# A change to a kernel

A Trainium2 kernel in raw Bass for eight cores. Each change is traced through the code before it is run; then its result is given, and at the end why.

## The inputs

From the reference program:

~~~python
D_MODEL = 1024
BATCH = 32
SEQ = 256
DEPTH = 2
DEC_BATCH = 2
DEC_SEQ = 4096
PAST_LEN = 256
GRID_W = 64
N_MIXERS = 2
N_ATTN_LAYERS = (DEPTH + N_MIXERS - 1) // N_MIXERS
N_CONV_LAYERS = DEPTH // N_MIXERS
HEAD_DIM = 64
N_HEADS = D_MODEL // HEAD_DIM
N_KV_HEADS = 4
GROUP = N_HEADS // N_KV_HEADS
WINDOW = 128
BLOCK = 128
ROPE_THETA = 10000.0
CONV_WIDTH = 31
CONV_PAD = (CONV_WIDTH - 1) // 2
D_FF = 4 * D_MODEL
N_MOD = 6
DN_ALPHA = (2.0 * DEPTH) ** 0.25
DN_BETA = (8.0 * DEPTH) ** -0.25
LN_EPS = 1e-5
NEG_INF = -1e30
ATTN_SCALE = HEAD_DIM ** -0.5
def setup_inputs(seed: int = 0) -> dict:
    key = jax.random.key(seed)
    ks = jax.random.split(key, 32)
    f32 = jnp.float32
    D = D_MODEL
    nrm = lambda k, shape, s: jax.random.normal(k, shape, f32) * s
    w_q_k = nrm(ks[0], (N_ATTN_LAYERS, D, (N_HEADS + N_KV_HEADS) * HEAD_DIM), D ** -0.5)
    w_v = nrm(ks[1], (N_ATTN_LAYERS, D, N_KV_HEADS * HEAD_DIM), DN_BETA * D ** -0.5)
    return {
        "x_prompt": nrm(ks[2], (BATCH, SEQ, D), 1.0),
        "x_sample": nrm(ks[3], (DEC_BATCH, DEC_SEQ, D), 1.0),
        "cache_k": nrm(ks[4], (DEC_BATCH, N_ATTN_LAYERS, PAST_LEN, N_KV_HEADS, HEAD_DIM), 1.0),
        "cache_v": nrm(ks[5], (DEC_BATCH, N_ATTN_LAYERS, PAST_LEN, N_KV_HEADS, HEAD_DIM), DN_BETA),
        "c": nrm(ks[6], (DEC_BATCH, D), 1.0),
        "c_ctx": nrm(ks[7], (D,), 1.0),
        "ada_w": nrm(ks[8], (DEPTH, D, N_MOD * D), 0.5 * D ** -0.5),
        "ada_b": nrm(ks[9], (DEPTH, N_MOD * D), 0.02),
        "attn_w_qkv": jnp.concatenate([w_q_k, w_v], axis=-1),
        "attn_w_o": nrm(ks[10], (N_ATTN_LAYERS, D, D), DN_BETA * D ** -0.5),
        "attn_sink": nrm(ks[11], (N_ATTN_LAYERS, N_HEADS), 0.5),
        "conv_pw1_w": nrm(ks[12], (N_CONV_LAYERS, D, 2 * D), D ** -0.5),
        "conv_pw1_b": nrm(ks[13], (N_CONV_LAYERS, 2 * D), 0.02),
        "conv_dw_w": nrm(ks[14], (N_CONV_LAYERS, CONV_WIDTH, D), CONV_WIDTH ** -0.5),
        "conv_dw_b": nrm(ks[15], (N_CONV_LAYERS, D), 0.02),
        "conv_norm_g": 1.0 + nrm(ks[16], (N_CONV_LAYERS, D), 0.02),
        "conv_norm_b": nrm(ks[17], (N_CONV_LAYERS, D), 0.02),
        "conv_pw2_w": nrm(ks[18], (N_CONV_LAYERS, D, D), DN_BETA * D ** -0.5),
        "conv_pw2_b": nrm(ks[19], (N_CONV_LAYERS, D), 0.02),
        "ln1_g": 1.0 + nrm(ks[20], (DEPTH, D), 0.02),
        "ln1_b": nrm(ks[21], (DEPTH, D), 0.02),
        "mlp_w1": nrm(ks[22], (DEPTH, D, D_FF), D ** -0.5),
        "mlp_b1": nrm(ks[23], (DEPTH, D_FF), 0.02),
        "mlp_w2": nrm(ks[24], (DEPTH, D_FF, D), DN_BETA * D_FF ** -0.5),
        "mlp_b2": nrm(ks[25], (DEPTH, D), 0.02),
        "ln2_g": 1.0 + nrm(ks[26], (DEPTH, D), 0.02),
        "ln2_b": nrm(ks[27], (DEPTH, D), 0.02),
    }
~~~

## The kernel

This version passes the check below. Parts that the changes do not touch are left out, as marked.

~~~python
import numpy as np
import concourse.bass as bass
import concourse.mybir as mybir
from concourse.bass_utils import run_bass_kernel_spmd
F32 = mybir.dt.float32
BF16 = mybir.dt.bfloat16
AF = mybir.ActivationFunctionType
ALU = mybir.AluOpType
DTSZ = {F32: 4, BF16: 2}
D = 1024
ALPHA = 4.0 ** 0.25
EPS = 1e-5
SCALE = 0.125
VEC_SPECS = [("ada_b0", 48), ("ada_b1", 48), ("ln1_g0", 8), ("ln1_b0", 8), ("ln2_g0", 8), ("ln2_b0", 8),
             ("ln1_g1", 8), ("ln1_b1", 8), ("ln2_g1", 8), ("ln2_b1", 8), ("b1_0", 32), ("b1_1", 32),
             ("b2_0", 8), ("b2_1", 8), ("pw1_b", 16), ("dw_b", 8), ("cn_g", 8), ("cn_b", 8),
             ("pw2_b", 8), ("es", 8), ("valid", 2)]
VOFF = {}
_o = 0
for _n, _c in VEC_SPECS:
    VOFF[_n] = _o
    _o += _c
NVEC = _o
PIECES = ([f"ada{l}_{j}{h}" for l in range(2) for j in range(6) for h in "ab"] + ["kv", "wqa", "wqb", "woa", "wob"] +
          [f"w{i}_{l}_{f}{h}" for l in range(2) for i in (1, 2) for f in range(4) for h in "ab"] +
          ["pvala", "pvalb", "pgatea", "pgateb", "dg0", "dg1", "pw2a", "pw2b"])
PIDX = {n: i for i, n in enumerate(PIECES)}
class Signal:
    def __init__(self, nc, name, known):
        self.name, self.sem, self.known = name, nc.alloc_semaphore(name), known
        self.count, self.values = 0, {}
    def on(self, event, by=1):
        assert event not in self.values, (self.name, event)
        self.count += by
        self.values[event] = self.count
        return self.sem, by
    def at(self, event):
        return self.known[event] if self.known is not None else 1
class After:
    def __init__(self, engine):
        self.engine, self.passed = engine, {}
    def wait_ge(self, signal, event):
        value = signal.at(event)
        if self.passed.get(signal.name, 0) < value:
            self.passed[signal.name] = value
            self.engine.wait_ge(signal.sem, value)
class Banks:
    def __init__(self, known):
        self.freed, self.known, self.values = [()] * 8, known, {}
    def fill(self, pe_after, bank, group, *freed_by):
        for signal, event in self.freed[bank]:
            pe_after.wait_ge(signal, event)
        assert group not in self.values, group
        self.freed[bank] = freed_by
        self.values[group] = bank
        return bank
    def of(self, group):
        return self.known[group] if self.known is not None else 0
TILES = [[(0, 512), (512, 512)], [(0, 352), (352, 352), (704, 352)]]
OWN0 = [0, 16]
OWN = [[(0, 512), (512, 512)], [(16, 512), (528, 512)]]
NTOK = [1024, 1056]
SEGS = [[(s * 256, 256, s * 286 + 15) for s in range(4)], [(0, 1056, 0)]]
UCOLS = [4 * 286, 1056]
QBLOCKS = [(1, 0, 16, 112)] + [(n + 2, 16 + n * 128, 128, 0) for n in range(8)] + [(10, 1040, 16, 0)]
SWAP16 = [(i + 16) % 32 for i in range(32)]
def tiles(s, stage):
    if (s, stage) == (1, "mlp1"):
        return OWN[1] + [(528, 256), (784, 256)]
    return (OWN if stage in ("pw2", "mlp1") else TILES)[s]
def whole(t):
    return min(t, 1)
def attn_units(s):
    out = []
    if s == 0:
        for jp in range(2):
            for b in range(8):
                out.append((len(out), jp, [("blk", b // 2 * 2), ("blk", b // 2 * 2 + 1)], b * 128, 128, [None, None], 0))
    else:
        for jp in range(2):
            for (e, qcol, nqw, mq0) in QBLOCKS:
                masks = [2 if e == 2 else 0, 3 if e == 9 else 1, None, None, None]
                out.append((len(out), jp, [("blk", e - 1), ("blk", e + 1), ("blk", e), ("ctx", 0), ("ctx", 1)], qcol, nqw, masks, mq0))
    return out
UNITS = [attn_units(0), attn_units(1)]
KEYS = [[(u[0], i) for u in UNITS[s] for i in range(len(u[2]))] for s in range(2)]
PT_SLOTS = 4
TAP_PARTS = [range(6 * i, 6 * i + 6 if i < 4 else 31) for i in range(5)]
def glu_parts(s, a0, tw):
    out, x0 = [], a0
    while x0 < a0 + tw:
        for (c0, ln, u0) in SEGS[s]:
            if c0 <= x0 < c0 + ln:
                e = min(a0 + tw, c0 + ln)
                out.append((x0, e - x0, u0 + x0 - c0))
                x0 = e
                break
    return out
def hids(s, l, f, t, h):
    return [("hid", s, l, f, t, m) for m in range(4 * h, 4 * h + 4)]
def lins(s, stage, f, t, h):
    return [("lin", s, stage, f, t, m) for m in range(4 * h, 4 * h + 4)]
def linear(s, stage):
    return [x for t in range(len(tiles(s, stage))) for h in range(2) for x in lins(s, stage, 0, t, h)]
def mlp(s, l):
    nt = len((TILES, OWN)[l][s])
    blocks = []
    for f in range(4):
        by_tile = [(t, h) for t in range(nt) for h in range(2)]
        by_half = [(t, h) for h in range(2) for t in range(nt)]
        o = [x for t, h in (by_tile if f == 0 else by_half) for x in hids(s, l, f, t, h)]
        if (s, l, f) == (1, 1, 3):
            by_tile = [(t, h) for t in (0, 2, 3) for h in range(2)]
        o += [x for t, h in (by_tile if f == 3 else by_half) for x in lins(s, f"mlp{l}", f, t, h)]
        blocks.append(o)
    return blocks
def glu(s):
    return [("glu", s, t, m) for h in range(2) for t in range(len(TILES[s])) for m in range(4 * h, 4 * h + 4)]
def attn(s, first, per):
    plan, n = [], len(KEYS[s])
    for k in range(n + 2):
        at = first + k * per
        if k < n:
            plan.append((at, ("sc", s, k)))
        if 0 <= k - 2 < n:
            plan.append((at, ("pv", s, k - 2)))
            u, i = KEYS[s][k - 2]
            if i == len(UNITS[s][u][2]) - 1:
                plan.append((at, ("den", s, u)))
                plan.append((at + 0.95 * per, ("ao", s, u)))
    return plan
def norm(key, first, r1, r2, lag=2):
    plan = [(first + c * r1, ("sq", key, c)) for c in range(8)]
    plan += [(first + c * r1 + lag, ("st", key, c)) for c in range(8)]
    end = first + 7 * r1 + lag
    plan += [(end + 1, ("var", key)), (end + 2, ("rstd", key))]
    plan += [(end + 3 + p * 2 * r2, ("nrm", key, p)) for p in range(4)]
    plan += [(end + 3 + p * 2 * r2 + 2.2, ("use", key, p)) for p in range(4)]
    if key[1] in ("wo", "mlp0", "pw2"):
        plan += [(end + 3 + p * 2 * r2 + 3.6, ("res", key, p)) for p in range(4)]
    return plan
def merge(main, *plans):
    todo = sorted((x for p in plans for x in p), key=lambda x: x[0])
    out, i = [], 0
    for n, step in enumerate(main):
        while i < len(todo) and todo[i][0] <= n:
            out.append(todo[i][1])
            i += 1
        out.append(step)
    return out + [x for _, x in todo[i:]]
def after(main, step):
    return main.index(step) + 1
def conv_part(s, work, lead, gap, span, start):
    main, plan, at = [], [], 0
    def other(n):
        nonlocal at
        main.extend(work[at:at + n])
        at += n
    other(lead)
    for o in range(2):
        main.append(("sec", "T"))
        for g in range(2):
            for part in range(5):
                main.append(("tap", s, o, g, part))
                other(gap)
        main.append(("sec", "D"))
        plan += norm((s, "cn", o), start + len(main) + 1, 1, 1.2 if s == 0 else 1)
        other(span)
    return main, plan, work[at:]
def schedule():
    o = [("sec", "A")]
    o += [("ada", 0, j, h) for j in range(2) for h in range(2)] + [("coef0", 0), ("coef0", 1)]
    for t in range(2):
        o += [("prep0", 0, t)] + [("k", 0, t, m) for m in range(2)] + [("v", 0, b) for b in range(4 * t, 4 * t + 4)]
    for h in range(2):
        o += [("q", 0, t, m) for t in range(2) for m in range(4 * h, 4 * h + 4)] + [("prep0", 1, h)]
    o += [("prep0", 1, 2), ("preph",)]
    main = [("rk", "halo", m) for m in range(2)] + [("v", 1, b) for b in (0, 1, 10, 11)]
    main += [("rk", t, m) for t in range(3) for m in range(2)] + [("rq", t, m) for h in range(2) for t in range(3) for m in range(4 * h, 4 * h + 4)]
    adas = [(2 + 4 * i, ("ada", 0, 2 + i // 2, i % 2)) for i in range(8)]
    o += [("sec", "B")] + merge(main, attn(0, 1, 1.05), adas)
    o += [("gate0", 0), ("gate0", 1), ("coef", 1, 0), ("coef", 1, 1)]
    b0 = mlp(0, 0)
    main = linear(0, "wo") + [("v", 1, b) for b in range(2, 10)] + b0[0][:8] + [("idle",)] * 8 + b0[0][8:] + b0[1] + b0[2]
    plans = [norm((0, "wo", 0), 2, 1, 1), norm((0, "wo", 1), 16.5, 1, 1, 3.5)]
    plans += [attn(1, 24, 0.87), [(42, ("sec", "C2"))]]
    plans += [[(70 + 4 * i, ("ada", 1, i // 2, i % 2)) for i in range(6)] + [(95, ("coef", 2, 0)), (95, ("coef", 2, 1))]]
    o += [("sec", "C")] + merge(main, *plans)
    c0, b1 = mlp(1, 0), mlp(0, 1)
    main = linear(1, "wo") + b0[3] + c0[0]
    plans = [norm((1, "wo", t), after(main, ("lin", 1, "wo", 0, t, 0)) + 1, 1, 1) for t in range(3)]
    x = after(main, ("lin", 0, "mlp0", 3, 0, 0)) + 1
    plans += [norm((0, "mlp0", 0), x, 1, 1.3), norm((0, "mlp0", 1), x + 11, 1, 1.3)]
    x = after(main, ("hid", 1, 0, 0, 0, 0))
    plans += [[(x + 4 * i, ("ada", 1, 3 + i // 2, i % 2)) for i in range(6)] + [(x + 30, ("coef", 3, 0)), (x + 30, ("coef", 3, 1))]]
    main += glu(0)
    part, plan, rest = conv_part(0, c0[1] + c0[2] + c0[3], 12, 1, 23, len(main))
# ... lines 198 to 205 left out
    part, plan, rest = conv_part(1, b1[1] + b1[2] + b1[3], 8, 1, 16, len(main))
# ... lines 207 to 228 left out
        _, s, stage, f, t, m = step
        name = f"w2_{stage[3]}_{f}" if stage[:3] == "mlp" else stage
        return [f"{name}{'ab'[m // 4]}.{s}"]
    if kind == "glu":
        return [f"pgate{'ab'[step[3] // 4]}.{step[1]}", f"pval{'ab'[step[3] // 4]}.{step[1]}"]
    if kind == "tap":
        return [f"dg{step[3]}.{step[1]}"]
    return []
SLOTS = 5
def place_pieces(steps):
    order, last = [], {}
    for n, step in enumerate(steps):
        for p in pieces_of(step):
            if p not in last:
                order.append(p)
            last[p] = n
    free, slot, before, loads = [(-1, i, None) for i in range(SLOTS)], {}, {}, {}
    for p in order:
        free.sort(key=lambda x: x[:2])
        n, i, prev = free.pop(0)
        slot[p], before[p] = i, prev
        loads.setdefault(n, []).append(("load", p))
        free.append((last[p], i, p))
    out = list(loads.get(-1, []))
    for n, step in enumerate(steps):
        out.append(step)
        out += loads.get(n, [])
    return out, slot, before, {p: steps[n] for p, n in last.items()}
STEPS, SLOT, BEFORE, LAST_USE = place_pieces(schedule())
def build_program(known=None):
    nc = bass.Bass("TRN2", target_bir_lowering=False)
    dI = lambda n, s: nc.dram_tensor(n, s, F32, kind="ExternalInput").ap()
    dO = lambda n, s: nc.dram_tensor(n, s, F32, kind="ExternalOutput").ap()
    W = dI("W", [len(PIECES), 128, 8, 512])
# ... lines 263 to 274 left out
    kPo = dO("kP", [128, 2, 1024])
    vPo = dO("vP", [128, 8, 256])
    def sb(name, shape, dtype):
        return nc.alloc_sbuf_tensor(name, [128] + shape, dtype).ap()
    VEC = sb("VEC", [NVEC], F32)
    MODS = sb("MODS", [2, 48, 2], F32)
    COEF = sb("COEF", [4, 2, 5, 8], F32)
    CTMP = sb("CTMP", [8], F32)
    EPSC = sb("EPSC", [2], F32)
    CIN = sb("CIN", [8, 2], F32)
    SILUC = sb("SILUC", [8, 32], BF16)
    MEANW = sb("MEANW", [128], BF16)
    ONES = sb("ONES", [64], BF16)
    RING = [sb(f"RING{i}", [8, 512], BF16) for i in range(SLOTS)]
    RP = sb("RP", [2, 8, 512], F32)
    H = [sb("HP", [8, 1024], BF16), sb("HS", [8, 1056], BF16)]
    RS_BYTES, X_BYTES = 8 * 1056 * 4, 64 * 1024
    ARENA = sb("ARENA", [(RS_BYTES + X_BYTES) // 4], F32)
    ps = nc.alloc_psum_tensor("ps", [128, 8, 512], F32).ap()
    def view(at, shape, dtype):
        cnt = int(np.prod(shape))
        assert at % 4 == 0 and at + cnt * DTSZ[dtype] <= RS_BYTES + X_BYTES, at
        ap = ARENA[:, at // 4:(at + cnt * DTSZ[dtype] + 3) // 4]
        if dtype != F32:
            ap = ap.bitcast(dtype)[:, 0:cnt]
        if len(shape) > 1:
            names = " ".join(f"d{i}" for i in range(len(shape)))
            ap = ap.rearrange(f"p ({names}) -> p {names}", **{f"d{i}": n for i, n in enumerate(shape)})
        return ap
    RS = view(0, [8, 1056], F32)
    XT = view(0, [3, 8, 352], F32)
    X0 = RS_BYTES
    Q = [view(X0 + 32768, [8, 1024], BF16), view(0, [8, 1056], BF16)]
    KT = [view(X0 + 24576, [2, 1024], BF16), view(16896, [2, 1536], BF16)]
    VA = [view(X0 + 28672, [8, 4, 64], BF16), view(23040, [12, 4, 64], BF16)]
    KC, VC = view(29184, [2, 256], BF16), view(30208, [2, 4, 64], BF16)
    XH = view(X0, [8, 512], F32)
    PT = view(X0, [PT_SLOTS, 1024], BF16)
    DEN = view(X0 + 8192, [2, 512], F32)
    RT = [[view(X0 + 12288 + i * 2048, [512], F32) for i in range(2)], [view(31232, [352], F32), view(X0 + 61440, [352], F32)]]
    HT = [view(X0 + 12288 + i * 2048, [512], F32) for i in range(3)]
    UP = [view(X0, [8, UCOLS[s]], BF16) for s in range(2)]
    HH = view(X0 + 16384, [8, 512], BF16)
    KOUT, VOUT = view(X0 + 49152, [2, 1024], F32), view(X0 + 57344, [8, 256], F32)
    ROPE = view(X0 + 49152, [2, 1536], F32)
    ACC = view(X0 + 49152, [8, 512], F32)
    ADAT = view(X0 + 63488, [4, 32], F32)
    ZB = [view(X0 + 18432 + i * 1024, [512], BF16) for i in range(4)]
    ZQ = [view(X0 + 22528 + i * 1024, [512], BF16) for i in range(4)]
    SG = [view(X0 + 18432 + i * 2048, [512], F32) for i in range(2)]
    RSTD = [view(X0 + 26624 + i * 2048, [512], F32) for i in range(2)]
    MASKS = view(X0 + 47616, [4, 128], BF16)
    HID = [view(X0 + 30720, [8, NTOK[s]], BF16) for s in range(2)]
    def vcol(name, i=0):
        o = VOFF[name] + i
        return VEC[:, o:o + 1]
    def vrange(name, n):
        return VEC[:, VOFF[name]:VOFF[name] + n]
    def cf(sub, cond, k, c):
        return COEF[:, sub, cond, k, c:c + 1]
    def res(s, c, a0, tw):
        return RP[:, a0 // 512, c, 0:tw] if s == 0 else RS[:, c, a0:a0 + tw]
    def z_of(key, c):
        s, stage, t = key
        if stage == "cn":
            return ACC[:, c, :]
        a0, tw = tiles(s, stage)[t]
        return res(s, c, a0, tw)
    def width(key):
        return 512 if key[1] == "cn" else tiles(key[0], key[1])[key[2]][1]
    NEXT = {"wo": ("mlp0", 1), "mlp0": ("pw1", 2), "pw2": ("mlp1", 3)}
    KEY_ORDER = [x[1] for x in STEPS if x[0] == "sq" and x[2] == 0]
    KEY_NO = {key: n for n, key in enumerate(KEY_ORDER)}
    CHUNKS = [(x[1], x[2]) for x in STEPS if x[0] == "sq"]
    CHUNK_NO = {x: n for n, x in enumerate(CHUNKS)}
    SC_ORDER = [(x[1], x[2]) for x in STEPS if x[0] == "sc"]
    SC_NO = {x: n for n, x in enumerate(SC_ORDER)}
    DEN_ORDER = [(x[1], x[2]) for x in STEPS if x[0] == "den"]
    HT_ORDER = [x for x in STEPS if x[0] == "hid" and x[1:3] == (0, 0)]
    HT_NO = {x: n for n, x in enumerate(HT_ORDER)}
    GLUS = [x for x in STEPS if x[0] == "glu"]
    GLU_NO = {x: n for n, x in enumerate(GLUS)}
    ADAS = [x for x in STEPS if x[0] == "ada"]
    ROPES = [x for x in STEPS if x[0] in ("rk", "rq")]
    ROPE_BUF = {x: 0 if x[1] == "halo" else n % 2 for n, x in enumerate(ROPES)}
    ROPE_PREV = {x: next((y for y in reversed(ROPES[:n]) if ROPE_BUF[y] == ROPE_BUF[x]), None) for n, x in enumerate(ROPES)}
    made = {}
    def signal(name):
        made[name] = Signal(nc, name, known[0][name] if known else None)
        return made[name]
    vec_in, cond_in, mask_in, rope_in = signal("vec_in"), signal("cond_in"), signal("mask_in"), signal("rope_in")
    w_in = [signal(f"w_in{i}") for i in range(SLOTS)]
    xp_in, xs_in = [signal(f"xp_in{t}") for t in range(2)], [signal(f"xs_in{t}") for t in range(3)]
    xr_in, xh_in, kc_in, vc_in = signal("xr_in"), signal("xh_in"), signal("kc_in"), signal("vc_in")
    k_out, v_out = signal("k_out"), signal("v_out")
# ... lines 370 to 372 left out
    prep_h, prep_r = signal("prep_h"), signal("prep_r")
    ada_turned = signal("ada_turned")
    k_mm, v_mm, q_mm, rope_mm = signal("k_mm"), signal("v_mm"), signal("q_mm"), signal("rope_mm")
    k_set, v_set, q_set = signal("k_set"), signal("v_set"), signal("q_set")
    k_copy, v_copy = signal("k_copy"), signal("v_copy")
    rope_a, rope_b, rope_sin, rope_set = signal("rope_a"), signal("rope_b"), signal("rope_sin"), signal("rope_set")
    sc_mm, exp_set, masked, pv_mm = signal("sc_mm"), signal("exp_set"), signal("masked"), signal("pv_mm")
    den_set, den_ln, rec_set, ao_set = signal("den_set"), signal("den_ln"), signal("rec_set"), signal("ao_set")
# ... lines 381 to 387 left out
    DONE = {"ada": ada_mm, "k": k_mm, "v": v_mm, "q": q_mm, "rk": rope_mm, "rq": rope_mm, "lin": lin_mm, "hid": hid_mm,
            "glu": val_mm, "tap": tap_mm}
    def square_by_dve(step):
        _, s, l, f, t, m = step
        return s == 0 and l == 0
    def hid_ready(step):
        return (hid_d if square_by_dve(step) else hid_a), step
    def pe_program(pe):
# ... lines 396 to 404 left out
        def bank(kind):
            n[kind] += 1
            return section[kind][n[kind] % len(section[kind])]
        def weights(p):
            q.wait_ge(w_in[SLOT[p]], p)
            return RING[SLOT[p]]
        for step in STEPS:
# ... lines 412 to 424 left out
            elif kind == "k" and step[3] == 0:
# ... lines 426 to 432 left out
                for kc in range(8):
                    q.wait_ge(prep_h, (0, "qkv", t, kc))
                    for m, x in enumerate(keys):
                        i = pe.matmul(ps[:, kb[m], 0:tw], slot[:, kc, m * 128:(m + 1) * 128], H[0][:, kc, a0:a0 + tw], start=kc == 0, stop=kc == 7)
# ... lines 437 to 443 left out
            elif kind == "v" and step[1] == 1:
# ... lines 445 to 447 left out
                if blk in (0, 1, 10, 11):
                    q.wait_ge(prep_h, ("halo", 7))
                    src, c0 = HH, (0, 128, 256, 384)[(0, 1, 10, 11).index(blk)]
                else:
                    q.wait_ge(prep_h, (1, "qkv", 2, 7))
                    src, c0 = H[1], 16 + (blk - 2) * 128
                for kc in range(8):
                    i = pe.matmul(ps[:, b, 0:256], src[:, kc, c0:c0 + 128], slot[:, kc, 256:512], start=kc == 0, stop=kc == 7)
                i.then_inc(*v_mm.on(step))
            elif kind == "q":
# ... lines 458 to 461 left out
                for kc in range(8):
                    q.wait_ge(prep_h, (0, "qkv", t, kc))
                    i = pe.matmul(ps[:, b, 0:tw], slot[:, kc, m % 4 * 128:(m % 4 + 1) * 128], H[0][:, kc, a0:a0 + tw], start=kc == 0, stop=kc == 7)
                i.then_inc(*q_mm.on(step))
            elif kind in ("rk", "rq"):
# ... lines 467 to 470 left out
                for kc in range(8):
                    q.wait_ge(prep_h, ("halo", kc) if t == "halo" else (1, "qkv", t, kc))
                    i = pe.matmul(ps[:, b, 0:tw], slot[:, kc, m % 4 * 128:(m % 4 + 1) * 128], src[:, kc, a0:a0 + tw], start=kc == 0, stop=kc == 7)
                i.then_inc(*rope_mm.on(step))
            elif kind == "sc":
                _, s, k = step
                u, i = KEYS[s][k]
                _, jp, keys, qcol, nqw, masks, mq0 = UNITS[s][u]
                blk, e = keys[i]
                if s == 0:
                    q.wait_ge(k_set, ("k", 0, 1, 1))
                    q.wait_ge(q_set, ("q", 0, 1, 7))
                else:
                    q.wait_ge(rope_set, ("rq", 2, 7))
                    q.wait_ge(kc_in, "kc")
                for b in range(2):
                    banks.fill(q, b, step + (b,), (exp_set, step))
                for half in range(2):
                    rows = slice(64 * half, 64 * half + 64)
                    k_ap = KC[rows, jp, e * 128:(e + 1) * 128] if blk == "ctx" else KT[s][rows, jp, e * 128:(e + 1) * 128]
                    mm = pe.matmul(ps[:, half, 0:4 * nqw], k_ap, Q[s][rows, 4 * jp:4 * jp + 4, qcol:qcol + nqw], start=True, stop=True)
                mm.then_inc(*sc_mm.on(step))
            elif kind == "pv":
# ... lines 494 to 507 left out
                if masks[i] is None:
                    q.wait_ge(exp_set, ("sc", s, k))
                else:
                    q.wait_ge(masked, ("sc", s, k))
                p_ap = PT[:, SC_NO[(s, k)] % PT_SLOTS, 0:8 * nqw].rearrange("p (j n) -> p j n", j=2)
                for half in range(2):
# ... lines 514 to 518 left out
            elif kind == "lin":
# ... lines 520 to 525 left out
                for kc in range(8):
                    if stage == "wo":
                        q.wait_ge(ao_set, (s, len(UNITS[s]) - 1))
                    elif stage == "pw2":
                        q.wait_ge(swish_set, (s, t, kc))
# ... lines 531 to 534 left out
            elif kind == "hid":
# ... lines 536 to 539 left out
                for kc in range(8):
                    q.wait_ge(prep_h, (s, f"mlp{l}", t, kc))
                    i = pe.matmul(ps[:, b, 0:tw], slot[:, kc, m % 4 * 128:(m % 4 + 1) * 128], H[s][:, kc, a0:a0 + tw], start=kc == 0, stop=kc == 7)
                i.then_inc(*hid_mm.on(step))
            elif kind == "st":
# ... lines 545 to 552 left out
                q.wait_ge(ln_sq, key + (c,))
                pe.matmul(ps[:, st_banks[1], 0:tw], MEANW, ZQ[no][:, 0:tw], start=c == 0, stop=c == 7).then_inc(*ln_mm.on(key + (c,)))
            elif kind == "glu":
                _, s, t, m = step
                a0, tw = TILES[s][t]
                for what, p in zip(("gate", "val"), pieces_of(step)):
                    slot = weights(p)
                    b = banks.fill(q, bank("lin"), (what,) + step, (gate_set, step) if what == "gate" else (up_set, step))
                    for kc in range(8):
                        q.wait_ge(prep_h, (s, "pw1", t, kc))
                        i = pe.matmul(ps[:, b, 0:tw], slot[:, kc, m % 4 * 128:(m % 4 + 1) * 128], H[s][:, kc, a0:a0 + tw], start=kc == 0, stop=kc == 7)
                    i.then_inc(*(gate_mm if what == "gate" else val_mm).on(step))
            elif kind == "tap":
                _, s, o, g, part = step
                slot = weights(f"dg{g}.{s}").rearrange("p c n -> p (c n)")
                q.wait_ge(up_set, ("glu", s, len(TILES[s]) - 1, 7))
                if s == 1:
                    q.wait_ge(up_set, "edges")
# ... lines 571 to 583 left out
    def act_program(act):
        q = After(act)
        q.wait_ge(cond_in, "c")
        act.activation(SILUC.rearrange("p c (a k) -> p c a k", k=2), CIN.unsqueeze(2).to_broadcast([128, 8, 16, 2]), AF.Silu).then_inc(*silu_set.on("silu"))
        q.wait_ge(vec_in, "vec")
        act.activation(vrange("es", 8), vrange("es", 8), AF.Exp).then_inc(*es_set.on("es"))
        q.wait_ge(const_set, "meanw")
        for step in STEPS:
            kind = step[0]
            if kind == "prep0":
# ... lines 594 to 597 left out
                for c in range(8):
                    act.activation(H[s][:, c, a0:a0 + tw], RP[:, t, c, :] if s == 0 else XT[:, t, c, :], AF.Identity, bias=cf(0, s, 1, c), scale=cf(0, s, 0, c)).then_inc(*prep_h.on((s, "qkv", t, c)))
            elif kind == "preph":
                q.wait_ge(xh_in, "x")
                for c in range(8):
                    act.activation(HH[:, c, :], XH[:, c, :], AF.Identity, bias=cf(0, 1, 1, c), scale=cf(0, 1, 0, c)).then_inc(*prep_h.on(("halo", c)))
            elif kind == "k":
                _, s, t, m = step
                a0, tw = TILES[0][t]
                q.wait_ge(k_mm, step)
                act.activation(KT[0][:, m, a0:a0 + tw], ps[:, banks.of(step), 0:tw], AF.Copy).then_inc(*k_set.on(step))
            elif kind == "v":
                _, s, blk = step
                q.wait_ge(v_mm, step)
                act.activation(VA[s][:, blk, :, :], ps[:, banks.of(step), 0:256].rearrange("p (j d) -> p j d", j=4), AF.Copy).then_inc(*v_set.on(step))
            elif kind == "sc":
                _, s, k = step
                nqw = UNITS[s][KEYS[s][k][0]][4]
                no = SC_NO[(s, k)]
                q.wait_ge(sc_mm, step)
                if no >= PT_SLOTS:
                    q.wait_ge(pv_mm, ("pv",) + SC_ORDER[no - PT_SLOTS])
                act.activation(PT[:, no % PT_SLOTS, 0:8 * nqw].rearrange("p (j n) -> p j n", j=2), ps[:, 0:2, 0:4 * nqw], AF.Exp, scale=SCALE).then_inc(*exp_set.on(step))
            elif kind == "den":
                _, s, u = step
                den = DEN[:, u % 2, 0:4 * UNITS[s][u][4]]
                q.wait_ge(den_set, (s, u))
                act.activation(den, den, AF.Ln).then_inc(*den_ln.on((s, u)))
                q.wait_ge(den_ln, (s, u))
                act.activation(den, den, AF.Exp, scale=-1.0).then_inc(*rec_set.on((s, u)))
            elif kind == "hid":
                _, s, l, f, t, m = step
                a0, tw = tiles(s, f"mlp{l}")[t]
                c0 = a0 - OWN0[s] if l == 1 else a0
                b = banks.of(step)
                q.wait_ge(hid_mm, step)
                if square_by_dve(step):
                    no = HT_NO[step]
                    if no >= 3:
                        q.wait_ge(hid_d, HT_ORDER[no - 3])
                    else:
                        q.wait_ge(rope_set, ROPES[-1])
                    act.activation(HT[no % 3][:, 0:tw], ps[:, b, 0:tw], AF.Relu, bias=vcol(f"b1_{l}", f * 8 + m)).then_inc(*relu_set.on(step))
                else:
                    act.activation(ps[:, b, 0:tw], ps[:, b, 0:tw], AF.Relu, bias=vcol(f"b1_{l}", f * 8 + m)).then_inc(*relu_set.on(step))
                    q.wait_ge(relu_set, step)
                    act.activation(HID[s][:, m, c0:c0 + tw], ps[:, b, 0:tw], AF.Square).then_inc(*hid_a.on(step))
            elif kind == "sq":
                _, key, c = step
                tw, no = width(key), CHUNK_NO[(key, c)]
                q.wait_ge(*z_written(key, c))
                if no >= 4:
                    q.wait_ge(ln_mm, CHUNKS[no - 4][0] + (CHUNKS[no - 4][1],))
                act.activation(ZQ[no % 4][:, 0:tw], z_of(key, c), AF.Square).then_inc(*ln_sq.on(key + (c,)))
            elif kind == "var":
                key = step[1]
# ... lines 654 to 656 left out
                if no >= 2:
                    q.wait_ge(ln_out, KEY_ORDER[no - 2] + (7,))
                act.activation(rstd, ps[:, banks.of(("ln1", key)), 0:width(key)], AF.Square).then_inc(*ln_msq.on(key))
            elif kind == "rstd":
                key = step[1]
                rstd = RSTD[KEY_NO[key] % 2][:, 0:width(key)]
                q.wait_ge(ln_var, key)
                act.activation(rstd, rstd, AF.Ln, bias=EPSC[:, 1:2] if key[1] == "wo" else EPSC[:, 0:1]).then_inc(*ln_lg.on(key))
                q.wait_ge(ln_lg, key)
                act.activation(rstd, rstd, AF.Exp, scale=-0.5).then_inc(*ln_rstd.on(key))
            elif kind == "use":
                _, key, p = step
                s, stage, t = key
                for c in (2 * p, 2 * p + 1):
                    z = z_of(key, c)
                    q.wait_ge(ln_out, key + (c,))
                    if stage == "cn":
                        h0 = OWN0[s] + t * 512
                        act.activation(H[s][:, c, h0:h0 + 512], z, AF.Silu, bias=vcol("cn_b", c), scale=vcol("cn_g", c)).then_inc(*swish_set.on((s, t, c)))
                    elif stage == "mlp1":
                        act.activation(z, z, AF.Identity, bias=vcol("ln2_b1", c), scale=vcol("ln2_g1", c)).then_inc(*fin_set.on(key + (c,)))
                    else:
                        stage2, sub = NEXT[stage]
                        a0, tw = tiles(s, stage)[t]
                        q.wait_ge(coef_set, ("coef", sub, s))
                        act.activation(H[s][:, c, a0:a0 + tw], z, AF.Identity, bias=cf(sub, s, 1, c), scale=cf(sub, s, 0, c)).then_inc(*prep_h.on((s, stage2, t, c)))
            elif kind == "glu":
                _, s, t, m = step
# ... lines 685 to 687 left out
                no = GLU_NO[step]
                q.wait_ge(ln_mm, (s, "mlp0", len(TILES[s]) - 1, 7))
                if no >= 2:
                    q.wait_ge(up_set, GLUS[no - 2])
                act.activation(SG[no % 2][:, 0:tw], ps[:, b, 0:tw], AF.Sigmoid, bias=vcol("pw1_b", 8 + m)).then_inc(*gate_set.on(step))
    def z_written(key, c):
        s, stage, t = key
        if stage == "cn":
            return conv_set, (s, t, c)
        return acc_set, ("lin", s, stage, 3 if stage[:3] == "mlp" else 0, t, c)
    def dve_program(dve):
# ... lines 699 to 705 left out
        for step in STEPS:
# ... lines 707 to 727 left out
            elif kind == "coef":
# ... lines 729 to 731 left out
                C = lambda k: COEF[:, sub, cond, k, :]
                mod = lambda j: MODS[:, l, (j0 + j) * 8:(j0 + j + 1) * 8, cond]
                q.wait_ge(mods_set, ("ada", l, j0 + 2, 1))
                if coef_last:
                    q.wait_ge(coef_set, coef_last[-1])
                coef_last.append(step)
                dve.tensor_scalar(CTMP, mod(1), 1.0, None, ALU.add).then_inc(*coef_set.on(step + (0,)))
                dve.tensor_scalar(C(2), vrange(g, 8), ALPHA, None, ALU.mult).then_inc(*coef_set.on(step + (1,)))
                dve.tensor_tensor(C(3), mod(2), vrange(bias, 8), ALU.mult).then_inc(*coef_set.on(step + (2,)))
                dve.tensor_copy(C(4), mod(2)).then_inc(*coef_set.on(step + (3,)))
# ... lines 742 to 748 left out
            elif kind == "k":
                _, s, t, m = step
                a0, tw = TILES[0][t]
                q.wait_ge(k_set, step)
                dve.tensor_copy(KOUT[:, m, a0:a0 + tw], ps[:, banks.of(step), 0:tw]).then_inc(*k_copy.on(step))
            elif kind == "v" and step[1] == 0:
                q.wait_ge(v_set, step)
                dve.tensor_copy(VOUT[:, step[2], :], ps[:, banks.of(step), 0:256]).then_inc(*v_copy.on(step))
            elif kind == "q":
                _, s, t, m = step
# ... lines 759 to 761 left out
            elif kind in ("rk", "rq"):
                _, t, m = step
                b, rt = banks.of(step), RT[ROPE_BUF[step]]
                q.wait_ge(rope_mm, step)
                q.wait_ge(rope_in, "rope")
                q.wait_ge(prep_h, ("halo", 7))
                if ROPE_PREV[step] is not None:
                    q.wait_ge(rope_set, ROPE_PREV[step])
                if t == "halo":
                    cos = ROPE[:, 0, :].rearrange("p (a n) -> p a n", n=256)[:, 0:6:5, :]
# ... lines 772 to 778 left out
            elif kind == "sc":
# ... lines 780 to 782 left out
                if masks[i] is not None:
                    p_ap = PT[:, SC_NO[(s, k)] % PT_SLOTS, 0:8 * nqw].rearrange("p (g q) -> p g q", g=8)
                    q.wait_ge(mask_in, "masks")
                    q.wait_ge(exp_set, step)
                    dve.tensor_tensor(p_ap, p_ap, MASKS[:, masks[i], mq0:mq0 + nqw].unsqueeze(1).to_broadcast([128, 8, nqw]), ALU.mult).then_inc(*masked.on(step))
            elif kind == "den":
                _, s, u = step
                _, jp, keys, qcol, nqw, masks, mq0 = UNITS[s][u]
                o = VOFF["es"] + 4 * jp
                q.wait_ge(pv_mm, ("pv", s, KEYS[s].index((u, len(keys) - 1))))
                q.wait_ge(es_set, "es")
                no = DEN_ORDER.index((s, u))
                if no > 1:
                    q.wait_ge(ao_set, DEN_ORDER[no - 2])
                dve.tensor_tensor(DEN[:, u % 2, 0:4 * nqw].rearrange("p (g q) -> p g q", g=4), ps[:, banks.of(("pd", s, u)), 0:4 * nqw].rearrange("p (g q) -> p g q", g=4),
                                  VEC[:, o:o + 4].unsqueeze(2).to_broadcast([128, 4, nqw]), ALU.add).then_inc(*den_set.on((s, u)))
            elif kind == "ao":
                _, s, u = step
                _, jp, keys, qcol, nqw, masks, mq0 = UNITS[s][u]
                q.wait_ge(rec_set, (s, u))
                dve.tensor_tensor(H[s][:, 4 * jp:4 * jp + 4, qcol:qcol + nqw], ps[:, banks.of(("po", s, u)), 0:4 * nqw].rearrange("p (g q) -> p g q", g=4),
                                  DEN[:, u % 2, 0:4 * nqw].rearrange("p (g q) -> p g q", g=4), ALU.mult).then_inc(*ao_set.on((s, u)))
            elif kind == "hid" and square_by_dve(step):
                _, s, l, f, t, m = step
                a0, tw = TILES[0][t]
                b = banks.of(step)
                q.wait_ge(relu_set, step)
                dve.scalar_tensor_tensor(HID[0][:, m, a0:a0 + tw], ps[:, b, 0:tw], vcol(f"b1_{l}", f * 8 + m), HT[HT_NO[step] % 3][:, 0:tw],
                                         ALU.add, ALU.mult).then_inc(*hid_d.on(step))
            elif kind == "lin":
# ... lines 813 to 823 left out
                elif stage == "pw2":
                    q.wait_ge(prep_r, (s, "pw1", len(TILES[s]) - 1, 7))
                else:
                    q.wait_ge(prep_r, (s, stage, t, m))
# ... lines 828 to 846 left out
            elif kind == "glu":
                _, s, t, m = step
                a0, tw = TILES[s][t]
                if t == 0 and m == 0:
                    if s == 0:
                        q.wait_ge(pv_mm, ("pv", 1, len(KEYS[1]) - 1))
                        q.wait_ge(rope_set, ROPES[-1])
                        q.wait_ge(ao_set, (1, len(UNITS[1]) - 1))
                        q.wait_ge(hid_d, HT_ORDER[-1])
                    else:
# ... lines 857 to 870 left out
                if s == 1 and t == 2 and m == 7:
                    q.wait_ge(up_set, step)
                    dve.tensor_scalar(UP[1][:, :, 0:16], UP[1][:, :, 0:16], vcol("valid", 0), None, ALU.mult).then_inc(*up_set.on("edge0"))
                    dve.tensor_scalar(UP[1][:, :, 1040:1056], UP[1][:, :, 1040:1056], vcol("valid", 1), None, ALU.mult).then_inc(*up_set.on("edges"))
            elif kind == "tap" and step[4] == 4:
                _, s, o, g, part = step
                q.wait_ge(tap_mm, step)
                if o == 0:
                    q.wait_ge(rope_set, ROPES[-1])
                else:
                    q.wait_ge(swish_set, (s, 0, 7))
                for i in range(4):
                    c = g * 4 + i
                    dve.tensor_scalar(ACC[:, c, :], ps[:, banks.of(("tap", s, o, g, i)), 0:512], vcol("dw_b", c), None, ALU.add).then_inc(*conv_set.on((s, o, c)))
    def pool_program(pool):
        q = After(pool)
        for step in STEPS:
# ... lines 888 to 896 left out
            elif step == ("sec", "C"):
                q.wait_ge(pv_mm, ("pv", 0, len(KEYS[0]) - 1))
                pool.dma_start(out=MASKS, in_=masks_d).then_inc(*mask_in.on("masks", 16))
            elif kind == "preph":
                q.wait_ge(prep_h, (1, "qkv", 2, 7))
                pool.dma_start(out=KC, in_=kctx_d).then_inc(*kc_in.on("kc", 16))
                pool.dma_start(out=VC, in_=vctx_d).then_inc(*vc_in.on("vc", 16))
            elif kind in ("rk", "rq"):
# ... lines 905 to 910 left out
                else:
                    a0, tw = TILES[1][t]
                    sin, t1, t2 = ROPE[:, 1, 240 + a0:240 + a0 + tw], rt[0][:, 0:tw], rt[1][:, 0:tw]
                    dst = KT[1][:, m, 240 + a0:240 + a0 + tw] if kind == "rk" else Q[1][:, m, a0:a0 + tw]
                q.wait_ge(prep_h, (1, "qkv", 2, 7))
                q.wait_ge(rope_b, step)
                pool.tensor_tensor(t2, t2, sin, ALU.mult).then_inc(*rope_sin.on(step))
                q.wait_ge(rope_sin, step)
                pool.tensor_tensor(dst, t1, t2, ALU.add).then_inc(*rope_set.on(step))
            elif kind == "sq":
                _, key, c = step
                tw, no = width(key), CHUNK_NO[(key, c)]
                q.wait_ge(*z_written(key, c))
                if no >= 4:
                    q.wait_ge(ln_mm, CHUNKS[no - 4][0] + (CHUNKS[no - 4][1],))
                pool.tensor_copy(ZB[no % 4][:, 0:tw], z_of(key, c)).then_inc(*ln_cp.on(key + (c,)))
            elif kind == "res":
                _, key, p = step
                s, stage, t = key
                stage2, sub = NEXT[stage]
                for c in (2 * p, 2 * p + 1):
                    z = z_of(key, c)
                    q.wait_ge(prep_h, (s, stage2, t, c))
                    pool.tensor_scalar(z, z, cf(sub, s, 2, c), cf(sub, s, 3, c), ALU.mult, ALU.add).then_inc(*prep_r.on((s, stage2, t, c)))
    def sp_program(sp):
        q = After(sp)
        sp.dma_start(out=VEC, in_=vecs_d).then_inc(*vec_in.on("vec", 16))
        sp.dma_start(out=CIN, in_=cT).then_inc(*cond_in.on("c", 16))
        sp.dma_start(out=RP[:, 0, :, :], in_=xP[:, 0, :, :]).then_inc(*xp_in[0].on("x", 16))
        q.wait_ge(w_in[SLOT["wqa"]], "wqa")
        for t in range(3):
            sp.dma_start(out=XT[:, t, :, :], in_=xT[:, t, :, :]).then_inc(*xs_in[t].on("x", 16))
        sp.dma_start(out=XH, in_=xH).then_inc(*xh_in.on("x", 16))
        q.wait_ge(k_copy, ("k", 0, 1, 1))
        sp.dma_start(out=kPo, in_=KOUT).then_inc(*k_out.on("k", 16))
        q.wait_ge(v_copy, ("v", 0, 7))
        sp.dma_start(out=vPo, in_=VOUT).then_inc(*v_out.on("v", 16))
        q.wait_ge(k_out, "k")
        q.wait_ge(v_out, "v")
        sp.dma_start(out=ROPE, in_=rope_d).then_inc(*rope_in.on("rope", 16))
        q.wait_ge(pv_mm, ("pv", 1, len(KEYS[1]) - 1))
        sp.dma_start(out=RS, in_=xS).then_inc(*xr_in.on("x", 16))
        for s, t in ((0, 0), (0, 1), (1, 0), (1, 2), (1, 3)):
            a0, tw = tiles(s, "mlp1")[t]
            d0 = a0 - OWN0[s]
            for c in range(0, 8, 2):
                q.wait_ge(fin_set, (s, "mlp1", t, c + 1))
                sp.dma_start(out=(yP, yS)[s][:, c:c + 2, d0:d0 + tw], in_=res(s, slice(c, c + 2), a0, tw)).then_inc(*y_out[s].on((t, c), 16))
        q.wait_ge(y_out[0], (1, 6))
        q.wait_ge(y_out[1], (3, 6))
# ... lines 961 to 967 left out
def _fm(v):
    v = np.asarray(v, np.float32).reshape(-1, 128)
    return np.ascontiguousarray(v.T)
def _wput(out, name, w):
    for i, h in enumerate("ab"):
        out[PIDX[name + h]] = w[:, i * 512:(i + 1) * 512].reshape(8, 128, 512).transpose(1, 0, 2)
def gather_core(r):
    k = r["kP"].reshape(2, 64, 2, 1024).transpose(3, 2, 0, 1).reshape(4, 256, 4, 64)
    return k, r["vP"].transpose(1, 0, 2).reshape(4, 256, 4, 64)
_NC_CACHE = {}
# ... lines 978 to 982 left out
    ada_w, ada_b, wqkv, wo = f(ada_w), f(ada_b), f(attn_w_qkv)[0], f(attn_w_o)[0]
# ... lines 984 to 1007 left out
    def put(name, arr):
        arr = np.asarray(arr, np.float32)
        vec[:, VOFF[name]:VOFF[name] + arr.shape[1]] = arr
# ... lines 1011 to 1028 left out
    for core in range(8):
        b, s0 = core // 4, (core % 4) * 1024
        xp = x_prompt[4 * core:4 * core + 4].reshape(1024, 8, 128).transpose(2, 1, 0)
        def tok(lo, hi):
            out = np.zeros((hi - lo, 1024), np.float32)
            a, e = max(lo, 0), min(hi, 4096)
            out[a - lo:e - lo] = x_sample[b, a:e]
            return out
# ... lines 1037 to 1068 left out
    for core in range(8):
# ... lines 1070 to 1076 left out
~~~

## The check

Each version is built for the chip and then run in the instruction-level simulator with its race detector on. The run must end, and the outputs must be finite and agree with the reference within bounds. A version can fail by a data race, a semaphore race, a deadlock, NaN or inf, wrong values, a read of memory that it has not written, or a refusal by the build. The simulator fills memory that was never written with NaN and refuses most reads of bytes that still belong to an earlier tile.

## Change 1, to the kernel above

~~~diff
--- before.py
+++ after.py
@@ -117,17 +117,15 @@
 def glu(s):
     return [("glu", s, t, m) for h in range(2) for t in range(len(TILES[s])) for m in range(4 * h, 4 * h + 4)]
 def attn(s, first, per):
-    plan, n = [], len(KEYS[s])
-    for k in range(n + 2):
-        at = first + k * per
-        if k < n:
-            plan.append((at, ("sc", s, k)))
-        if 0 <= k - 2 < n:
-            plan.append((at, ("pv", s, k - 2)))
-            u, i = KEYS[s][k - 2]
-            if i == len(UNITS[s][u][2]) - 1:
-                plan.append((at, ("den", s, u)))
-                plan.append((at + 0.95 * per, ("ao", s, u)))
+    plan = []
+    for k, (u, i) in enumerate(KEYS[s]):
+        behind = max(3.5 - 0.5 * i, 2) if s == 1 else 2
+        at = first + (k + behind) * per
+        plan.append((first + k * per, ("sc", s, k)))
+        plan.append((at, ("pv", s, k)))
+        if i == len(UNITS[s][u][2]) - 1:
+            plan.append((at, ("den", s, u)))
+            plan.append((at + 0.95 * per, ("ao", s, u)))
     return plan
 def norm(key, first, r1, r2, lag=2):
     plan = [(first + c * r1, ("sq", key, c)) for c in range(8)]
@@ -159,10 +157,12 @@
     other(lead)
     for o in range(2):
         main.append(("sec", "T"))
+        other(2)
         for g in range(2):
-            for part in range(5):
+            for part in range(len(TAP_PARTS)):
                 main.append(("tap", s, o, g, part))
                 other(gap)
+            other(2)
         main.append(("sec", "D"))
         plan += norm((s, "cn", o), start + len(main) + 1, 1, 1.2 if s == 0 else 1)
         other(span)
@@ -175,13 +175,16 @@
     for h in range(2):
         o += [("q", 0, t, m) for t in range(2) for m in range(4 * h, 4 * h + 4)] + [("prep0", 1, h)]
     o += [("prep0", 1, 2), ("preph",)]
-    main = [("rk", "halo", m) for m in range(2)] + [("v", 1, b) for b in (0, 1, 10, 11)]
-    main += [("rk", t, m) for t in range(3) for m in range(2)] + [("rq", t, m) for h in range(2) for t in range(3) for m in range(4 * h, 4 * h + 4)]
-    adas = [(2 + 4 * i, ("ada", 0, 2 + i // 2, i % 2)) for i in range(8)]
-    o += [("sec", "B")] + merge(main, attn(0, 1, 1.05), adas)
+    main = [("rk", t, m) for t in range(3) for m in range(2)]
+    main += [("rk", "halo", m) for m in range(2)] + [("v", 1, b) for b in (0, 1, 10, 11)]
+    main += [("rq", t, m) for t in range(3) for m in range(4)]
+    adas = [(4 + 2.5 * i, ("ada", 0, 2 + i // 2, i % 2)) for i in range(8)]
+    o += [("sec", "B")] + merge(main, attn(0, 1, 0.7), adas)
     o += [("gate0", 0), ("gate0", 1), ("coef", 1, 0), ("coef", 1, 1)]
     b0 = mlp(0, 0)
-    main = linear(0, "wo") + [("v", 1, b) for b in range(2, 10)] + b0[0][:8] + [("idle",)] * 8 + b0[0][8:] + b0[1] + b0[2]
+    main = linear(0, "wo") + [("v", 1, b) for b in range(2, 10)]
+    late = [("rq", t, m) for t in range(3) for m in range(4, 8)]
+    main += [x for i in range(8) for x in (b0[0][i], late[i])] + late[8:] + b0[0][8:] + b0[1] + b0[2]
     plans = [norm((0, "wo", 0), 2, 1, 1), norm((0, "wo", 1), 16.5, 1, 1, 3.5)]
     plans += [attn(1, 24, 0.87), [(42, ("sec", "C2"))]]
     plans += [[(70 + 4 * i, ("ada", 1, i // 2, i % 2)) for i in range(6)] + [(95, ("coef", 2, 0)), (95, ("coef", 2, 1))]]
@@ -235,6 +238,7 @@
         return [f"dg{step[3]}.{step[1]}"]
     return []
 SLOTS = 5
+HOLD = {"ada0_2a": ("preph",), "ada0_2b": ("preph",)}
 def place_pieces(steps):
     order, last = [], {}
     for n, step in enumerate(steps):
@@ -246,6 +250,8 @@
     for p in order:
         free.sort(key=lambda x: x[:2])
         n, i, prev = free.pop(0)
+        if p in HOLD:
+            n = max(n, steps.index(HOLD[p]))
         slot[p], before[p] = i, prev
         loads.setdefault(n, []).append(("load", p))
         free.append((last[p], i, p))
@@ -311,7 +317,8 @@
     XH = view(X0, [8, 512], F32)
     PT = view(X0, [PT_SLOTS, 1024], BF16)
     DEN = view(X0 + 8192, [2, 512], F32)
-    RT = [[view(X0 + 12288 + i * 2048, [512], F32) for i in range(2)], [view(31232, [352], F32), view(X0 + 61440, [352], F32)]]
+    RT = [[view(X0 + 12288 + i * 2048, [512], F32) for i in range(2)], [view(31232, [352], F32), view(X0 + 61440, [352], F32)],
+          [view(X0 + 64000, [352], F32), view(X0 + 54336, [352], F32)]]
     HT = [view(X0 + 12288 + i * 2048, [512], F32) for i in range(3)]
     UP = [view(X0, [8, UCOLS[s]], BF16) for s in range(2)]
     HH = view(X0 + 16384, [8, 512], BF16)
@@ -356,8 +363,9 @@
     GLU_NO = {x: n for n, x in enumerate(GLUS)}
     ADAS = [x for x in STEPS if x[0] == "ada"]
     ROPES = [x for x in STEPS if x[0] in ("rk", "rq")]
-    ROPE_BUF = {x: 0 if x[1] == "halo" else n % 2 for n, x in enumerate(ROPES)}
-    ROPE_PREV = {x: next((y for y in reversed(ROPES[:n]) if ROPE_BUF[y] == ROPE_BUF[x]), None) for n, x in enumerate(ROPES)}
+    ROPE_BUF = {x: 0 if x[1] == "halo" else n % 2 + (2 if x[0] == "rq" and x[2] >= 4 else 0) for n, x in enumerate(ROPES)}
+    ROPE_BUF = {x: {3: 1}.get(i, i) for x, i in ROPE_BUF.items()}
+    ROPE_PREV = {x: next((y for y in reversed(ROPES[:n]) if ROPE_BUF[y] == ROPE_BUF[x]), ("rk", "halo", 1) if ROPE_BUF[x] == 2 else None) for n, x in enumerate(ROPES)}
     made = {}
     def signal(name):
         made[name] = Signal(nc, name, known[0][name] if known else None)
@@ -481,7 +489,7 @@
                     q.wait_ge(k_set, ("k", 0, 1, 1))
                     q.wait_ge(q_set, ("q", 0, 1, 7))
                 else:
-                    q.wait_ge(rope_set, ("rq", 2, 7))
+                    q.wait_ge(rope_set, ("rq", 2, 4 * jp + 3))
                     q.wait_ge(kc_in, "kc")
                 for b in range(2):
                     banks.fill(q, b, step + (b,), (exp_set, step))
@@ -610,11 +618,18 @@
                 _, s, blk = step
                 q.wait_ge(v_mm, step)
                 act.activation(VA[s][:, blk, :, :], ps[:, banks.of(step), 0:256].rearrange("p (j d) -> p j d", j=4), AF.Copy).then_inc(*v_set.on(step))
+                if step == ("v", 0, 7):
+                    q.wait_ge(k_copy, ("k", 0, 1, 1))
+                    act.dma_start(out=kPo, in_=KOUT).then_inc(*k_out.on("k", 16))
+                    q.wait_ge(v_copy, ("v", 0, 7))
+                    act.dma_start(out=vPo, in_=VOUT).then_inc(*v_out.on("v", 16))
             elif kind == "sc":
                 _, s, k = step
                 nqw = UNITS[s][KEYS[s][k][0]][4]
                 no = SC_NO[(s, k)]
                 q.wait_ge(sc_mm, step)
+                if no == 0:
+                    q.wait_ge(prep_h, ("halo", 7))
                 if no >= PT_SLOTS:
                     q.wait_ge(pv_mm, ("pv",) + SC_ORDER[no - PT_SLOTS])
                 act.activation(PT[:, no % PT_SLOTS, 0:8 * nqw].rearrange("p (j n) -> p j n", j=2), ps[:, 0:2, 0:4 * nqw], AF.Exp, scale=SCALE).then_inc(*exp_set.on(step))
@@ -636,7 +651,7 @@
                     if no >= 3:
                         q.wait_ge(hid_d, HT_ORDER[no - 3])
                     else:
-                        q.wait_ge(rope_set, ROPES[-1])
+                        q.wait_ge(rope_set, ("rq", 2, 3))
                     act.activation(HT[no % 3][:, 0:tw], ps[:, b, 0:tw], AF.Relu, bias=vcol(f"b1_{l}", f * 8 + m)).then_inc(*relu_set.on(step))
                 else:
                     act.activation(ps[:, b, 0:tw], ps[:, b, 0:tw], AF.Relu, bias=vcol(f"b1_{l}", f * 8 + m)).then_inc(*relu_set.on(step))
@@ -941,10 +956,6 @@
         for t in range(3):
             sp.dma_start(out=XT[:, t, :, :], in_=xT[:, t, :, :]).then_inc(*xs_in[t].on("x", 16))
         sp.dma_start(out=XH, in_=xH).then_inc(*xh_in.on("x", 16))
-        q.wait_ge(k_copy, ("k", 0, 1, 1))
-        sp.dma_start(out=kPo, in_=KOUT).then_inc(*k_out.on("k", 16))
-        q.wait_ge(v_copy, ("v", 0, 7))
-        sp.dma_start(out=vPo, in_=VOUT).then_inc(*v_out.on("v", 16))
         q.wait_ge(k_out, "k")
         q.wait_ge(v_out, "v")
         sp.dma_start(out=ROPE, in_=rope_d).then_inc(*rope_in.on("rope", 16))
~~~

### Trace

1. The hunks in order.
 - `attn`: pv trails sc by a per-key `behind`; touches the order of sc/pv/den/ao, so PT slots and H writes.
 - `conv_part`: `other(2)` before the taps and after each group.
 - `schedule`: rk tiles before halo; rq m 0-3 in section B; rq m 4-7 (`late`) in section C, interleaved with `b0[0]`.
 - `HOLD`: two ada loads held to `preph`.
 - `RT`: third pair at X0+64000 and X0+54336.
 - `ROPE_BUF`/`ROPE_PREV`: buffers for late rq.
 - sc wait: `("rq", 2, 4 * jp + 3)`.
 - kPo/vPo DMAs move from SP to ACT, with their copy waits.
 - first exp waits on `("halo", 7)`.
 - HT's first-use wait becomes `("rq", 2, 3)`.

2. `attn` for s=1: with i = 0..4, `behind` is 3.5, 3, 2.5, 2, 2, so the pv offsets are 3.5, 4, 4.5, 5, 6, and the next unit starts at 8.5. They rise, so pv order equals key order. Can PT's four slots lock up? exp of sc k+4 waits for pv k; pv k is at k+3.5 at most, sc k+4 is at k+4, so on PE the pv comes first. For s=0 `behind` is 2 as before. The order of PE waits always points backward, so no cycle.

3. RT[2] space. X0+64000+1408 = X0+65408, below X0+65536. ADAT is X0+63488 with 512 bytes, ending at X0+64000, so they meet without overlap. VOUT (X0+57344..65536) overlaps, but `rope_in` follows `v_out`, and rope steps wait for `rope_in`. The second view, X0+54336, is byte 5184 of ROPE: row 0 columns 1296..1535 and row 1 columns 0..111. Late rq reads columns 240..1295 of both rows. Only halo reads the clobbered columns, and the fallback `("rk", "halo", 1)` in `ROPE_PREV` makes the first buffer-2 use wait for `rope_set` of the last halo step. Closed.

4. Rope buffers. ROPES has rk n=0..5, halo 6-7, early rq 8..19, late rq 20..31. Late numbers give 2, 3, 2, 3..., with 3 mapped to 1. n=21 finds n=19 as the previous user of buffer 1. Buffer 0, which shares X0+12288..16384 with HT[0] and HT[1], has its last user in early rq, n=18, so HT's wait on `("rq", 2, 3)` (n=19) covers it. HT[2] overlaps HH; the halo v matmuls precede rq (2,3) on PE, whose matmuls complete in program order per the Trainium skill's TensorE page. Closed.

5. sc for jp=0 reads Q[1] chunks 0-3, written by rq m 0-3; the wait on (2,3) covers these. For jp=1 (from key 50) the wait is on (2,7). Both hold, since `rope_set` counts in ROPES order on Pool. PT overlaps XH: ACT's first exp waits `("halo", 7)`; DEN's writes follow pv, which follows that exp.

6. kPo/vPo on ACT: at step v(0,7) ACT waits for `k_copy` and `v_copy`, whose DVE producers need only `k_set`/`v_set` already issued on ACT above. SP then waits for `k_out`, `v_out` before ROPE, as before. No cycle.

7. Late rq reads its source in section C. Its matmul reads `src[:, kc, a0:a0 + tw]` for all kc 0..7, after waiting on `prep_h` `(1, "qkv", t, kc)`. The writer of that event is `act.activation(H[s][:, c, a0:a0 + tw]`, so for a tile t the source is H[1] (the line binding `src` is left out, but this event names no other buffer). Who else writes H[1] in section C? The `ao` step: `H[s][:, 4 * jp:4 * jp + 4, qcol:qcol + nqw]`. Does it run before a late rq?

8. Positions in `main` of section C: `linear(0, "wo")` is 2 tiles × 8 = 16, v blocks 2..9 fill 16..23, then pairs from 24: hid at 24, rq(0,4) at 25, rq(0,5) at 27, rq(0,6) at 29, hid at 30, rq(0,7) at 31, rq(1,4) at 33, and rq(1,7) at 39; t=2 takes 40..43. `attn(1, 24, 0.87)`: unit 0 (e=1, qcol 0, nqw 16, jp 0) ends at k=4, so pv and den stand at 24 + 6 × 0.87 = 29.22 and ao at 29.22 + 0.8265 = 30.05. `merge` emits it before main index 31. So ao(1,0) stands before rq(0,7) in STEPS.

9. Overlap: ao(1,0) writes H[1] chunks 0-3, columns 0..15. rq(0,7) has a0=0, tw=352, and reads those columns for kc 0..3. What orders them? The ao branch waits only for `rec_set`; den waits for `pv_mm` of key 4, `es_set` and an older `ao_set`. None needs rq(0,7). DVE's rope step for rq(0,7), with its `rope_mm` wait, comes after ao in DVE's stream. ACT's Ln and Exp need only `den_set` and `den_ln`.

10. The other direction: could PE wait for this ao before rq(0,7)? The rq waits are weights, its bank and `prep_h`. Before rq(0,7), a PE wait on this ao would come from reusing its po bank; unit 1's first pv (k=5) is at 24 + 8.5 × 0.87 = 31.4, after index 31. sc steps free through `exp_set`. hid at 30 needs bank and weight events of earlier steps. Even if some hidden wait ordered it so, Q would be computed from overwritten input.

11. Remaining units: unit 1 (columns 16..143) has ao at about 34.4, after rq(0,7), whose DVE step with its `rope_mm` wait precedes it. Unit 3 (272..399) has ao at about 43.1, after rq(1,7) at 39. So only unit 0 meets a later read.

12. `HOLD`: the load moves to `preph`; the ada steps that use it are in section B, so no user precedes it. `other(2)` shifts MLP steps around taps; the section bank lists are left out, so bank sharing there cannot be judged.

13. The fault is on every schedule of this program: DVE's attention output of unit (1,0) and PE's read for rq(0,7) touch H[1] chunks 0-3, columns 0..15, with no semaphore path between them. The likely report is a data race on that buffer; wrong values would be the second form. The rest closes on printed lines apart from the hidden banks.

Verdict before the run: it fails with a data race (chance of passing: 7 in 100).

### Result

The version failed with a data race.

~~~text
RaceCondition: Single-core race (core 0)
WRITE(HS) without proper synchronization with prior op READ(HS) which is PE instruction #1311, but this WRITE is only synchronized with PE instructions through #1306.
Prior Instruction I-1642 :  PE Matmult out=[dt.float32@ps_set+2048:[[4096, 128], [1, 352]]] in=[dt.bfloat16@HS_set:[[8448, 128], [1, 352]], dt.bfloat16@RING1_set+384:[[4096, 128], [1, 128]]] start_tensor_calc=True stop_tensor_calc=False tile_size=(128, 128) tile_position=(0, 0) 
Current Instruction I-17455 : DVE TensorTensor out=[dt.bfloat16@HS_set:[[8448, 128], [1056, 4], [1, 16]]] in=[dt.float32@ps_set+1024:[[4096, 128], [1, 64]], dt.float32@ARENA_set+10496:[[24832, 128], [1, 64]]] op=AluOpType.mult  update:S[ao_set]++1
~~~

## Trying a fix

Steps 8 and 9 found it. PE #1311 is the first matmul of rq(0,7) (RING1+384, 352 columns); the DVE multiply is ao(1,0) (HS, 4 chunks, 16 columns), synchronized with PE only through #1306. The repair can put rq(0,7) before ao(1,0); swapping each pair does.

~~~diff
--- before.py
+++ after.py
@@ -185,5 +185,5 @@
     main = linear(0, "wo") + [("v", 1, b) for b in range(2, 10)]
     late = [("rq", t, m) for t in range(3) for m in range(4, 8)]
-    main += [x for i in range(8) for x in (b0[0][i], late[i])] + late[8:] + b0[0][8:] + b0[1] + b0[2]
+    main += [x for i in range(8) for x in (late[i], b0[0][i])] + late[8:] + b0[0][8:] + b0[1] + b0[2]
     plans = [norm((0, "wo", 0), 2, 1, 1), norm((0, "wo", 1), 16.5, 1, 1, 3.5)]
     plans += [attn(1, 24, 0.87), [(42, ("sec", "C2"))]]
~~~

rq(0,7) moves to index 30, while ao(1,0) stays at 30.05 and is merged before index 31. DVE then passes the rope_mm wait of rq(0,7) before it writes H[1]. Units 1 and 3 keep their distance from tiles 0 and 1. The margin is thin but fixed arithmetic. The swap also changes bank rotation; waits still point backward. A second hidden fault in the left-out banks or tap sections is the main risk. Chance of passing: 82 in 100.

The patched version passed the check.

The run confirms that swapping each pair clears the race under the check; the patched version was not run on a chip. It is a cure: DVE now waits for the matmuls of `rq(0,7)` in its own earlier step. Each of the first eight `hid` steps moves one place later in `main`. The 0.05 margin in `merge` is the only guard. A later start, `attn(1, 25, 0.87)`, would put `ao(1,0)` at 31.05 and widen it, but that was not run, and the bank lists that it would also meet are left out.

## Why change 1 failed

A write by one engine over a buffer that another engine still reads needs a wait that leads back to that read. Before change 1, every s=1 `sc` step waited for `rope_set` of `("rq", 2, 7)`, so no `ao` of s=1 could write before the last `rq` matmul. Change 1 let the jp=0 units start after `("rq", 2, 3)` and put `rq(0,7)` behind `ao(1,0)` in the step order. A chip could be harmed too: the skill overview says engines run unsynchronised except through semaphores, and here overwritten Q input can be read.

The trace in hindsight. The forecast was right. Steps 7 to 9 decided it, and they hold. Step 8's positions hold on a recount: the pairs start at 24, the eighth `late` step stands at 39 and `late[8:]` fills 40..43. The result settles step 10's doubt: no hidden wait ordered the pair. Step 7 rested on the left-out binding of `src`, which the message confirms as HS. Step 12 rested on left-out bank lists; the patched version keeps the `other(2)` placement and passed.

To carry over. When matmuls that read a buffer are moved later, beside steps that overwrite that buffer, list every reader still to come at each overwrite and find the wait that holds the write behind it.
